# Transformer block with sliding-window attention, mLSTM branch and gated feed-forward

A Trainium2 kernel in Tile, and a series of changes to it. Each change is traced through the code, then its result is given.

The kernel keeps most activations feature-major in 1024-token rows, one `blk` tile per 128 features, and runs attention, an mLSTM over eight chunks of 128 tokens, two gated merges, an output projection and a feed-forward of 22 blocks in groups of two. Most projections split both operands into a high and a low `F32R` part and add three matmuls per term in PSUM; `weights` loads a raw tile by DMA and makes the two parts on ScalarE and VectorE. The large tiles share the `blk` tag with 38 slots, while `wraw`, `whi`, `wlo`, `wk`, `mm` and `aux` are short rings of their own. The kernel writes no semaphores: dependencies between reads and writes of tiles order the engines, and a tile's slot passes on once all its accesses are done.

## The inputs

The reference program's inputs, by name, type and shape:

~~~text
x: float32 [1, 1024, 1024]
norm1_g: float32 [1, 1024]
w_in: float32 [1, 1024, 4360]
conv_w: float32 [1, 4, 512]
conv_b: float32 [1, 512]
i_bias: float32 [1, 4]
f_bias: float32 [1, 4]
mlstm_norm_g: float32 [1, 512]
attn_sinks: float32 [1, 8]
w_attn_branch: float32 [1, 512, 1024]
w_mlstm_branch: float32 [1, 512, 1024]
w_out: float32 [1, 1024, 1024]
norm2_g: float32 [1, 1024]
w_ffn_gate: float32 [1, 1024, 2816]
w_ffn_up: float32 [1, 1024, 2816]
w_ffn_down: float32 [1, 2816, 1024]
final_norm_g: float32 [1024]
~~~

## The kernel

This version passes the check below.

~~~python
from contextlib import ExitStack
import numpy as np
import concourse.bass as bass
import concourse.tile as tile
from concourse import mybir
from concourse._compat import with_exitstack
F32 = mybir.dt.float32
F32R = mybir.dt.float32r
AF = mybir.ActivationFunctionType
ALU = mybir.AluOpType
PSUM = bass.MemoryType.PSUM
P = 128
S = 1024
D = 1024
FF = 2816
KD = D // P
NF = FF // P
NT = S // P
HALF = 512
EPS = 1e-6
BIG = 3.0e38
C_G1, C_G2, C_G3, C_GM, C_CW, C_CB, C_SINK, C_IB, C_FB, C_END = 0, 8, 16, 24, 28, 44, 48, 56, 57, 58
@with_exitstack
def hybrid_block(ctx, tc, xT, par, cst, cmask, abias, w_fm, w_mv, w_br, w_o, w_gu, w_dn, out):
    nc = tc.nc
    V, A, G, T = nc.vector, nc.scalar, nc.gpsimd, nc.tensor
    cp = ctx.enter_context(tc.tile_pool(name="cp", bufs=1))
    sb = ctx.enter_context(tc.tile_pool(name="sb", bufs=1))
    wp = ctx.enter_context(tc.tile_pool(name="wp", bufs=3))
    wk = ctx.enter_context(tc.tile_pool(name="wk", bufs=3))
    sm = ctx.enter_context(tc.tile_pool(name="sm", bufs=2))
    pm = ctx.enter_context(tc.tile_pool(name="pm", bufs=3, space=PSUM))
    pa = ctx.enter_context(tc.tile_pool(name="pa", bufs=5, space=PSUM))
    NB = 38
    def blk(name, dtype=F32, n=1024):
        return sb.tile([P, n], dtype, name=name, tag="blk", bufs=NB)
    def work(name, dtype=F32, n=HALF):
        return wk.tile([P, n], dtype, name=name, tag="wk", bufs=4)
    def mm_ps():
        return pm.tile([P, HALF], F32, name="mm", tag="mm", bufs=3)
    def aux_ps():
        return pa.tile([P, HALF], F32, name="aux", tag="aux", bufs=5)
    def weights(src, n):
        raw = wp.tile([P, n], F32, name="wraw", tag="wraw", bufs=2)
        nc.sync.dma_start(out=raw, in_=src)
        hi = wp.tile([P, n], F32R, name="whi", tag="whi", bufs=3)
        lo = wp.tile([P, n], F32R, name="wlo", tag="wlo", bufs=3)
        A.activation(hi, raw, AF.Copy)
        V.tensor_tensor(lo, raw, hi.bitcast(F32), ALU.subtract)
        return hi, lo
    def product(ps, terms):
        n = len(terms)
        for i, (ah, al, bh, bl) in enumerate(terms):
            T.matmul(ps, ah, bh, start=(i == 0), stop=False)
            T.matmul(ps, ah, bl, start=False, stop=False)
            T.matmul(ps, al, bh, start=False, stop=(i == n - 1))
    prm = cp.tile([P, C_END], F32, name="prm")
    nc.sync.dma_start(out=prm, in_=par)
    idn = cp.tile([P, P], F32, name="idn")
    nc.sync.dma_start(out=idn, in_=cst)
    ones = cp.tile([P, P], F32, name="ones")
    V.memset(ones, 1.0)
    nhalf = cp.tile([P, 8], F32, name="nhalf")
    V.memset(nhalf, -0.5)
    nsink = cp.tile([P, 8], F32, name="nsink")
    V.tensor_scalar(nsink, prm[:, C_SINK:C_SINK + 8], -1.0, None, ALU.mult)
    def rms_rows(ps_ss, n, R_list, col0, nt):
        ms = sm.tile([P, 8], F32, name="ms")
        V.tensor_scalar(ms[:, :nt], ps_ss, 1.0 / n, EPS, ALU.mult, ALU.add)
        rs = sm.tile([P, 8], F32, name="rs")
        G.tensor_tensor(rs[:, :nt], ms[:, :nt], nhalf[:, :nt], ALU.pow)
        for h in range(nt // 4):
            pr = aux_ps()
            for t in range(4):
                i = h * 4 + t
                T.matmul(pr[:, t * P:(t + 1) * P], rs[:, i:i + 1].to_broadcast([P, P]), idn, start=True, stop=True)
            A.activation(R_list[h], pr, AF.Copy)
        return rs
    def by_token(rows_, nt):
        ps = aux_ps()
        for h, r in enumerate(rows_):
            row_ = work("srow")
            V.tensor_copy(row_[0:1, :], r[0:1, :])
            for t in range(4):
                T.matmul(ps[:, h * 4 + t:h * 4 + t + 1], row_[0:1, t * P:(t + 1) * P], ones[0:1, 0:1], start=True, stop=True)
        return ps[:, 0:nt]
    uh, ul, ss1 = [], [], aux_ps()
    sq = []
    for k in range(KD):
        xr = blk("xr")
        nc.sync.dma_start(out=xr, in_=xT[k])
        h_, l_ = blk("uh", F32R), blk("ul", F32R)
        g = prm[:, C_G1 + k:C_G1 + k + 1]
        A.activation(h_, xr, AF.Copy, scale=g)
        V.scalar_tensor_tensor(l_, xr, g, h_.bitcast(F32), ALU.mult, ALU.subtract)
        s_ = blk("xsq")
        A.activation(s_, xr, AF.Square)
        uh.append(h_)
        ul.append(l_)
        sq.append(s_)
    for t in range(NT):
        for k in range(KD):
            T.matmul(ss1[:, t:t + 1], sq[k][:, t * P:(t + 1) * P], ones[:, 0:1], start=(k == 0), stop=(k == KD - 1))
    Rt = cp.tile([P, S], F32, name="Rt", tag="Rt", bufs=1)
    rstd = rms_rows(ss1[:, 0:NT], D, [Rt[:, 0:HALF], Rt[:, HALF:S]], 0, NT)
    rstd1 = cp.tile([P, NT], F32, name="rstd1")
    V.tensor_copy(rstd1, rstd[:, :NT])
    def hs(h):
        return slice(h * HALF, (h + 1) * HALF)
    def proj(wt, act_h, act_l, nk, h):
        ps = mm_ps()
        product(ps, [(wt[0][:, k * P:(k + 1) * P], wt[1][:, k * P:(k + 1) * P], act_h(k, h), act_l(k, h))
                     for k in range(nk)])
        return ps
    u_h = lambda k, h: uh[k][:, hs(h)]
    u_l = lambda k, h: ul[k][:, hs(h)]
    ab = [blk("ab") for _ in range(2)]
    for i in range(2):
        nc.sync.dma_start(out=ab[i], in_=abias[i])
    abv = [a.rearrange("p (h k) -> p h k", h=4) for a in ab]
    qT = []
    for i in range(4):
        wt = weights(w_fm[i], 1024)
        q_ = blk("qT")
        for h in range(2):
            ps = proj(wt, u_h, u_l, KD, h)
            V.scalar_tensor_tensor(q_[:, hs(h)], ps, 0.125, Rt[:, hs(h)], ALU.mult, ALU.mult)
        qT.append(q_)
    wt = weights(w_fm[4], 1024)
    kT = blk("kT")
    for h in range(2):
        ps = proj(wt, u_h, u_l, KD, h)
        V.tensor_tensor(kT[:, hs(h)], ps, Rt[:, hs(h)], ALU.mult)
    wt = weights(w_fm[5], 1024)
    vT = blk("vT")
    vtok = blk("vtok")
    for h in range(2):
        ps = proj(wt, u_h, u_l, KD, h)
        A.activation(vT[:, hs(h)], ps, AF.Copy)
        pt = aux_ps()
        for t in range(4):
            i = h * 4 + t
            T.transpose(pt[:, t * P:(t + 1) * P], vT[:, i * P:(i + 1) * P], idn)
        for t in range(4):
            i = h * 4 + t
            A.activation(vtok[:, i * P:(i + 1) * P], pt[:, t * P:(t + 1) * P], AF.Copy, scale=rstd1[:, i:i + 1])
    oh = [[None, None], [None, None]]
    ol = [[None, None], [None, None]]
    def attn_unit(n, g):
        half, pos = n // 4, (n % 4) * P
        if g == 0 and n % 4 == 0:
            for p in range(2):
                oh[half][p] = blk("oh", F32R)
                ol[half][p] = blk("ol", F32R)
        k0 = 1 if n == 0 else 0
        c0 = k0 * P
        rows = slice(g * 64, g * 64 + 64)
        s_ = blk("s")
        sv = s_.rearrange("p (h k) -> p h k", h=4)
        mx = sm.tile([P, 4], F32, name="mx")
        for p in range(2):
            ps = aux_ps()
            pv = ps.rearrange("p (h k) -> p h k", h=2)
            for i in range(2):
                T.matmul(pv[:, i, c0:256], qT[2 * p + i][rows, n * P:(n + 1) * P],
                         kT[rows, (n - 1) * P + c0:(n + 1) * P], start=True, stop=True)
            for i in range(2):
                hh = 2 * p + i
                V.tensor_tensor_reduce(sv[:, hh, c0:256], pv[:, i, c0:256], abv[g][:, hh, c0:256], 1.0, -BIG,
                                       ALU.add, ALU.max, mx[:, hh:hh + 1])
        sk = slice(g * 4, g * 4 + 4)
        nm = sm.tile([P, 4], F32, name="nm")
        V.scalar_tensor_tensor(nm, mx, -1.0, nsink[:, sk], ALU.mult, ALU.min)
        es = sm.tile([P, 4], F32, name="es")
        V.tensor_tensor(es, nm, nsink[:, sk], ALU.subtract)
        den = sm.tile([P, 4], F32, name="den")
        for hh in range(4):
            A.activation(sv[:, hh, c0:256], sv[:, hh, c0:256], AF.Exp, bias=nm[:, hh:hh + 1], scale=1.0,
                         accum_out=den[:, hh:hh + 1])
        A.activation(es, es, AF.Exp)
        V.tensor_tensor(den, den, es, ALU.add)
        rec = sm.tile([P, 4], F32, name="rec")
        V.reciprocal(rec, den)
        for hh in range(4):
            G.tensor_scalar(sv[:, hh, c0:256], sv[:, hh, c0:256], rec[:, hh:hh + 1], 1.0, ALU.mult, ALU.mult)
        pt_ = blk("pt")
        for kb in range(k0, 2):
            ps = aux_ps()
            for hh in range(4):
                T.transpose(ps[:, hh * P:(hh + 1) * P], sv[:, hh, kb * P:(kb + 1) * P], idn)
            A.activation(pt_[:, kb * HALF:(kb + 1) * HALF], ps, AF.Copy)
        po = aux_ps()
        for kb in range(k0, 2):
            i = n - 1 + kb
            T.matmul(po, vtok[:, i * P:(i + 1) * P], pt_[:, kb * HALF:(kb + 1) * HALF], start=(kb == k0), stop=(kb == 1))
        for p in range(2):
            src = po[rows, p * 256:(p + 1) * 256].rearrange("p (h q) -> p h q", h=2)
            dh = oh[half][p].rearrange("p (h q) -> p h q", h=2)[rows, :, pos:pos + P]
            dl = ol[half][p].rearrange("p (h q) -> p h q", h=2)[rows, :, pos:pos + P]
            A.activation(dh, src, AF.Copy)
            V.tensor_tensor(dl, src, dh.bitcast(F32), ALU.subtract)
    for n in range(NT):
        for g in range(2):
            attn_unit(n, g)
    qk = [[None, None], [None, None]]
    for i in range(4):
        wt = weights(w_fm[6 + i], 1024)
        cr = blk("cr", F32, 1032)
        V.memset(cr[:, 0:3], 0.0)
        for h in range(2):
            ps = proj(wt, u_h, u_l, KD, h)
            V.tensor_tensor(cr[:, 3 + h * HALF:3 + (h + 1) * HALF], ps, Rt[:, hs(h)], ALU.mult)
            acc = work("acc")
            cw = lambda j: prm[:, C_CW + i * 4 + j:C_CW + i * 4 + j + 1]
            V.tensor_scalar(acc, cr[:, h * HALF:h * HALF + HALF], cw(0), None, ALU.mult)
            for j in range(1, 4):
                V.scalar_tensor_tensor(acc, cr[:, h * HALF + j:h * HALF + j + HALF], cw(j), acc, ALU.mult, ALU.add)
            if i % 2 == 0:
                qk[i // 2][h] = blk("qk")
            A.activation(qk[i // 2][h][:, (i % 2) * HALF:(i % 2 + 1) * HALF], acc, AF.Silu,
                         bias=prm[:, C_CB + i:C_CB + i + 1])
    gt = cp.tile([P, 64], F32, name="gt")
    vb = [blk("vb", F32, 1032) for _ in range(4)]
    vbv = [b.rearrange("p (c h v) -> p c h v", c=2, h=4) for b in vb]
    for b in vbv:
        V.memset(b[:, :, :, 128:129], 1.0)
    for grp in range(2):
        ws_ = [weights(w_mv[grp, i], 1040) for i in range(2)]
        for t in range(NT):
            ps = mm_ps()
            n = 0
            for k in range(KD):
                wh, wl = ws_[k // 4]
                cs = slice((k % 4) * 260, (k % 4) * 260 + 260)
                ts = slice(t * P, (t + 1) * P)
                T.matmul(ps[:, 0:260], uh[k][:, ts], wh[:, cs], start=(k == 0), stop=False)
                T.matmul(ps[:, 0:260], uh[k][:, ts], wl[:, cs], start=False, stop=False)
                T.matmul(ps[:, 0:260], ul[k][:, ts], wh[:, cs], start=False, stop=(k == KD - 1))
            A.activation(vbv[t // 2][:, t % 2, grp * 2:grp * 2 + 2, 0:128],
                         ps[:, 0:256].rearrange("p (h v) -> p h v", h=2), AF.Copy, scale=rstd1[:, t:t + 1])
            V.tensor_scalar(gt[:, grp * 32 + t * 4:grp * 32 + t * 4 + 4], ps[:, 256:260], rstd1[:, t:t + 1], None, ALU.mult)
    gb = blk("gb")
    gv = gb.rearrange("p (a t) -> p a t", a=8)
    ga_ = blk("ga_")
    gw = ga_.rearrange("p (a t) -> p a t", a=8)
    r32 = slice(0, 32)
    pg = aux_ps()
    for a in range(2):
        T.transpose(pg[r32, a * P:(a + 1) * P], gt[:, a * 32:(a + 1) * 32], idn)
    ip, f_, na, lf, b_, cz = (gv[r32, a, :] for a in range(6))
    z, wi, enm, wst, nmu, mu = (gw[r32, a, :] for a in range(6))
    V.tensor_scalar(ip, pg[r32, 0:P], prm[r32, C_IB:C_IB + 1], None, ALU.add)
    V.tensor_scalar(f_, pg[r32, P:2 * P], prm[r32, C_FB:C_FB + 1], None, ALU.add)
    V.scalar_tensor_tensor(na, f_, -1.0, f_, ALU.mult, ALU.min)
    A.activation(na, na, AF.Exp)
    A.activation(na, na, AF.Ln, bias=1.0)
    V.scalar_tensor_tensor(lf, f_, 0.0, na, ALU.min, ALU.subtract)
    V.tensor_tensor_scan(b_, ones[r32, :], lf, 0.0, ALU.mult, ALU.add)
    V.tensor_tensor(z, ip, b_, ALU.subtract)
    V.tensor_tensor_scan(cz, z, z, -BIG, ALU.max, ALU.max)
    pc = aux_ps()
    T.matmul(pc[0:1, 0:32], b_[:, P - 1:P], idn[r32, r32], start=True, stop=True)
    T.matmul(pc[0:1, 32:64], cz[:, P - 1:P], idn[r32, r32], start=True, stop=True)
    row = sm.tile([1, 64], F32, name="row", bufs=1)
    V.tensor_copy(row, pc[0:1, 0:64])
    mpr = sm.tile([1, 36], F32, name="mpr", bufs=1)
    V.memset(mpr[:, 0:4], 0.0)
    rv = row.rearrange("p (a c h) -> p a c h", a=2, h=4)
    mv_ = mpr.rearrange("p (c h) -> p c h", h=4)
    for h in range(4):
        V.tensor_tensor_scan(mv_[:, 1:9, h], rv[:, 1, :, h], rv[:, 0, :, h], 0.0, ALU.max, ALU.add)
    pc2 = aux_ps()
    T.matmul(pc2[r32, 0:1], mpr[0:1, 0:32], ones[0:1, 0:1], start=True, stop=True)
    mp = sm.tile([32, 1], F32, name="mp", bufs=1)
    V.tensor_copy(mp, pc2[r32, 0:1])
    V.tensor_scalar(mu, cz, mp, None, ALU.max)
    V.tensor_scalar(nmu, mu, -1.0, None, ALU.mult)
    A.activation(wi, mu, AF.Exp, bias=mp, scale=-1.0)
    V.tensor_tensor(na, b_, mu, ALU.add)
    A.activation(enm, na, AF.Exp, scale=-1.0)
    A.activation(wst, z, AF.Exp, bias=nmu[:, P - 1:P], scale=1.0)
    V.tensor_scalar(wst, wst, 0.125, None, ALU.mult)
    dg = sm.tile([32, 32], F32, name="dg", bufs=1)
    V.tensor_scalar(dg, idn[r32, r32], wi[:, P - 1:P], None, ALU.mult)
    pt = aux_ps()
    for a in range(4):
        T.transpose(pt[:, a * 32:(a + 1) * 32], gw[r32, a, :], idn[r32, r32])
    T.matmul(pt[:, 128:160], ones[r32, :], dg, start=True, stop=True)
    gtok = cp.tile([P, 160], F32, name="gtok")
    V.tensor_copy(gtok, pt[:, 0:160])
    tz, twi, tenm, tws, tdec = (gtok[:, a * 32:(a + 1) * 32] for a in range(5))
    mb = blk("mb")
    nc.sync.dma_start(out=mb[:, 0:HALF], in_=cmask)
    mbr = blk("mbr", F32R)
    V.tensor_copy(mbr[:, 0:HALF], mb[:, 0:HALF])
    V.tensor_copy(mbr[:, HALF:HALF + P], idn)
    hT = [[None, None], [None, None]]
    C = None
    for c in range(NT):
        half, pos = c // 4, (c % 4) * P
        if c % 4 == 0:
            for p in range(2):
                hT[half][p] = blk("hT")
        vc = vbv[c // 2][:, c % 2]
        q_, k_ = qk[0][half], qk[1][half]
        hd = lambda t_, h: t_[(h % 2) * 64:(h % 2) * 64 + 64, (h // 2) * HALF + pos:(h // 2) * HALF + pos + P]
        col = lambda t_, h: t_[:, c * 4 + h:c * 4 + h + 1]
        col4 = lambda t_: t_[:, c * 4:c * 4 + 4]
        slot = lambda h: slice(((h % 2) * 2 + h // 2) * P, ((h % 2) * 2 + h // 2 + 1) * P)
        pw = aux_ps()
        T.matmul(pw, mbr[:, HALF:HALF + P], mbr[:, 0:HALF], start=True, stop=False)
        for h in range(4):
            j = c * 4 + h
            T.matmul(pw[:, slot(h)], idn[r32, j:j + 1].to_broadcast([32, P]), nmu, start=False, stop=(h == 3))
        w_ = work("w")
        for h in range(4):
            A.activation(w_[:, slot(h)], pw[:, slot(h)], AF.Exp, bias=col(tz, h), scale=1.0)
        sw = work("sw")
        for e in range(2):
            psc = aux_ps()
            for i in range(2):
                h = 2 * i + e
                T.matmul(psc[:, i * P:(i + 1) * P], hd(k_, h), hd(q_, h), start=True, stop=True)
            es_ = slice(e * 256, e * 256 + 256)
            V.scalar_tensor_tensor(sw[:, es_], psc[:, 0:256], 0.125, w_[:, es_], ALU.mult, ALU.mult)
        num = wk.tile([P, 4, 129], F32, name="num", bufs=2)
        if c > 0:
            for e in range(2):
                pq = aux_ps()
                pqv = pq[:, 0:258].rearrange("p (h v) -> p h v", h=2)
                for i in range(2):
                    h = 2 * i + e
                    T.matmul(pqv[:, i], hd(q_, h), C[e * 64:e * 64 + 64, i], start=True, stop=True)
                for i in range(2):
                    h = 2 * i + e
                    A.activation(num[:, h], pqv[:, i], AF.Copy, scale=col(twi, h))
        for p in range(2):
            pn = aux_ps()
            pnv = pn[:, 0:258].rearrange("p (h v) -> p h v", h=2)
            for i in range(2):
                h = 2 * p + i
                T.matmul(pnv[:, i], sw[:, slot(h)], vc[:, h], start=True, stop=True)
            if c == 0:
                V.tensor_copy(num[:, 2 * p:2 * p + 2], pnv)
            else:
                V.tensor_tensor(num[:, 2 * p:2 * p + 2], pnv, num[:, 2 * p:2 * p + 2], ALU.add)
        den = sm.tile([P, 4], F32, name="mden")
        V.scalar_tensor_tensor(den, num[:, :, 128], -1.0, num[:, :, 128], ALU.mult, ALU.max)
        V.tensor_tensor(den, den, col4(tenm), ALU.max)
        V.reciprocal(den, den)
        ssq = sm.tile([P, 4], F32, name="mss")
        junk = work("junk")
        for h in range(4):
            A.activation(junk[:, h * P:(h + 1) * P], num[:, h, 0:128], AF.Square, scale=den[:, h:h + 1],
                         accum_out=ssq[:, h:h + 1])
        V.tensor_scalar(ssq, ssq, 1.0 / 128, EPS, ALU.mult, ALU.add)
        G.tensor_tensor(ssq, ssq, nhalf[:, 0:4], ALU.pow)
        V.tensor_tensor(den, den, ssq, ALU.mult)
        hn = work("hn")
        for h in range(4):
            G.tensor_scalar(hn[:, h * P:(h + 1) * P], num[:, h, 0:128], den[:, h:h + 1], 1.0, ALU.mult, ALU.mult)
        ph = aux_ps()
        for h in range(4):
            T.transpose(ph[:, h * P:(h + 1) * P], hn[:, h * P:(h + 1) * P], idn)
        for p in range(2):
            A.activation(hT[half][p].rearrange("p (h t) -> p h t", h=2)[:, :, pos:pos + P],
                         ph[:, p * 256:(p + 1) * 256].rearrange("p (h t) -> p h t", h=2), AF.Copy)
        if c < NT - 1:
            pk = aux_ps()
            for p in range(2):
                T.transpose(pk[:, p * P:(p + 1) * P], k_[:, p * HALF + pos:p * HALF + pos + P], idn)
            kw = work("kw")
            V.tensor_tensor(kw[:, 0:256].rearrange("p (h d) -> p h d", h=4),
                            pk[:, 0:256].rearrange("p (h d) -> p h d", h=4),
                            col4(tws).unsqueeze(2).to_broadcast([P, 4, 64]), ALU.mult)
            Cn = wk.tile([P, 2, 129], F32, name="C", bufs=2)
            for p in range(2):
                pcc = aux_ps()
                pcv = pcc[:, 0:258].rearrange("p (h v) -> p h v", h=2)
                for i in range(2):
                    T.matmul(pcv[:, i], kw[:, p * P:(p + 1) * P], vc[:, 2 * p + i], start=True, stop=True)
                for i in range(2):
                    r = slice(i * 64, i * 64 + 64)
                    if C is None:
                        V.tensor_copy(Cn[r, p], pcv[r, i])
                    else:
                        V.scalar_tensor_tensor(Cn[r, p], C[r, p], col(tdec, 2 * p + i)[r], pcv[r, i], ALU.mult, ALU.add)
            C = Cn
    def pair_view(b):
        return b.rearrange("p (h t) -> p h t", h=2)
    def gate(wt, h):
        ps = proj(wt, u_h, u_l, KD, h)
        sg = work("sg")
        V.tensor_tensor(sg, ps, Rt[:, hs(h)], ALU.mult)
        A.activation(sg, sg, AF.Sigmoid)
        return sg
    mg = []
    for j in range(KD):
        wt = weights(w_fm[10 + j], 1024)
        wy = weights(w_br[j], HALF)
        m_ = blk("mg")
        for h in range(2):
            sg = gate(wt, h)
            py = proj(wy, lambda k, hh: pair_view(oh[hh][k // 2])[:, k % 2], lambda k, hh: pair_view(ol[hh][k // 2])[:, k % 2], 4, h)
            V.tensor_tensor(m_[:, hs(h)], py, sg, ALU.mult)
        mg.append(m_)
    hh_ = [[None, None], [None, None]]
    hl_ = [[None, None], [None, None]]
    for i in range(4):
        wt = weights(w_fm[18 + i], 1024)
        for h in range(2):
            if i % 2 == 0:
                hh_[h][i // 2] = blk("hh", F32R)
                hl_[h][i // 2] = blk("hl", F32R)
            sg = gate(wt, h)
            V.scalar_tensor_tensor(sg, pair_view(hT[h][i // 2])[:, i % 2], prm[:, C_GM + i:C_GM + i + 1], sg, ALU.mult, ALU.mult)
            a_, b2 = pair_view(hh_[h][i // 2])[:, i % 2], pair_view(hl_[h][i // 2])[:, i % 2]
            A.activation(a_, sg, AF.Copy)
            V.tensor_tensor(b2, sg, a_.bitcast(F32), ALU.subtract)
    mh, ml = [], []
    for j in range(KD):
        wt = weights(w_fm[22 + j], 1024)
        wy = weights(w_br[8 + j], HALF)
        a_, b2 = blk("mh", F32R), blk("ml", F32R)
        for h in range(2):
            sg = gate(wt, h)
            py = proj(wy, lambda k, hh: pair_view(hh_[hh][k // 2])[:, k % 2], lambda k, hh: pair_view(hl_[hh][k // 2])[:, k % 2], 4, h)
            V.tensor_tensor(sg, py, sg, ALU.mult)
            V.tensor_tensor(sg, sg, mg[j][:, hs(h)], ALU.add)
            A.activation(a_[:, hs(h)], sg, AF.Copy)
            V.tensor_tensor(b2[:, hs(h)], sg, a_[:, hs(h)].bitcast(F32), ALU.subtract)
        mh.append(a_)
        ml.append(b2)
    x2, fh, fl = [], [], []
    ss2 = [aux_ps(), aux_ps()]
    for j in range(KD):
        wt = weights(w_o[j], 1024)
        x_ = blk("x2")
        nc.sync.dma_start(out=x_, in_=xT[j])
        a_, b2 = blk("fh", F32R), blk("fl", F32R)
        g = prm[:, C_G2 + j:C_G2 + j + 1]
        for h in range(2):
            ps = proj(wt, lambda k, hh: mh[k][:, hs(hh)], lambda k, hh: ml[k][:, hs(hh)], KD, h)
            V.tensor_tensor(x_[:, hs(h)], ps, x_[:, hs(h)], ALU.add)
            A.activation(a_[:, hs(h)], x_[:, hs(h)], AF.Copy, scale=g)
            V.scalar_tensor_tensor(b2[:, hs(h)], x_[:, hs(h)], g, a_[:, hs(h)].bitcast(F32), ALU.mult, ALU.subtract)
            s_ = work("sq2")
            A.activation(s_, x_[:, hs(h)], AF.Square)
            T.matmul(ss2[h][0:1, :], ones[:, 0:1], s_, start=(j == 0), stop=(j == KD - 1))
        x2.append(x_)
        fh.append(a_)
        fl.append(b2)
    R2 = cp.tile([P, S], F32, name="R2", tag="Rt", bufs=1)
    rms_rows(by_token(ss2, NT), D, [R2[:, 0:HALF], R2[:, HALF:S]], 0, NT)
    f_h = lambda k, h: fh[k][:, hs(h)]
    f_l = lambda k, h: fl[k][:, hs(h)]
    GRP = 2
    NG = NF // GRP
    def gate_up(gi):
        res = []
        for i in range(GRP):
            wg = weights(w_gu[(gi * GRP + i) * 2], 1024)
            wu = weights(w_gu[(gi * GRP + i) * 2 + 1], 1024)
            a_, b2 = blk("gh", F32R), blk("gl", F32R)
            for h in range(2):
                pg_ = proj(wg, f_h, f_l, KD, h)
                sg = work("sg")
                V.tensor_tensor(sg, pg_, R2[:, hs(h)], ALU.mult)
                A.activation(sg, sg, AF.Silu)
                pu = proj(wu, f_h, f_l, KD, h)
                hu = work("hu")
                V.tensor_tensor(hu, pu, R2[:, hs(h)], ALU.mult)
                V.tensor_tensor(hu, hu, sg, ALU.mult)
                A.activation(a_[:, hs(h)], hu, AF.Copy)
                V.tensor_tensor(b2[:, hs(h)], hu, a_[:, hs(h)].bitcast(F32), ALU.subtract)
            res.append((a_, b2))
        return res
    def down(gi, res, after=None):
        wd = []
        for i in range(GRP):
            raw = wp.tile([P, 1024], F32, name="wraw", tag="wraw", bufs=2)
            nc.sync.dma_start(out=raw, in_=w_dn[gi * GRP + i])
            a_, b2 = blk("dh", F32R), blk("dl", F32R)
            A.activation(a_, raw, AF.Copy)
            V.tensor_tensor(b2, raw, a_.bitcast(F32), ALU.subtract)
            wd.append((a_, b2))
        for h in range(2):
            for j in range(KD):
                ps = mm_ps()
                js = slice(j * P, (j + 1) * P)
                product(ps, [(wd[i][0][:, js], wd[i][1][:, js], res[i][0][:, hs(h)], res[i][1][:, hs(h)]) for i in range(GRP)])
                V.tensor_tensor(x2[j][:, hs(h)], ps, x2[j][:, hs(h)], ALU.add)
                if after is not None:
                    after(h, j)
    ss3 = [None, None]
    R3 = blk("R3")
    def after(h, j):
        if j == 0:
            ss3[h] = aux_ps()
        s_ = work("sq3")
        A.activation(s_, x2[j][:, hs(h)], AF.Square)
        T.matmul(ss3[h][0:1, :], ones[:, 0:1], s_, start=(j == 0), stop=(j == KD - 1))
        if j == KD - 1:
            rms_rows(by_token([ss3[h]], 4), D, [R3[:, hs(h)]], 0, 4)
            for i in range(KD):
                V.scalar_tensor_tensor(x2[i][:, hs(h)], x2[i][:, hs(h)], prm[:, C_G3 + i:C_G3 + i + 1], R3[:, hs(h)], ALU.mult, ALU.mult)
                nc.sync.dma_start(out=out[i][:, hs(h)], in_=x2[i][:, hs(h)])
    prev = gate_up(0)
    for gi in range(NG):
        nxt = gate_up(gi + 1) if gi + 1 < NG else None
        down(gi, prev, after if gi == NG - 1 else None)
        prev = nxt
def _layout(i):
    f = np.float32
    a = {k: np.asarray(v) for k, v in i.items()}
    x = a["x"][0]
    xT = np.ascontiguousarray(x.T).reshape(KD, P, S)
    par = np.zeros((P, C_END), f)
    par[:, C_G1:C_G1 + 8] = a["norm1_g"][0].reshape(8, P).T
    par[:, C_G2:C_G2 + 8] = a["norm2_g"][0].reshape(8, P).T
    par[:, C_G3:C_G3 + 8] = a["final_norm_g"].reshape(8, P).T
    par[:, C_GM:C_GM + 4] = a["mlstm_norm_g"][0].reshape(4, P).T
    par[:, C_CW:C_CW + 16] = a["conv_w"][0].reshape(4, 4, P).transpose(2, 1, 0).reshape(P, 16)
    par[:, C_CB:C_CB + 4] = a["conv_b"][0].reshape(4, P).T
    par[:, C_SINK:C_SINK + 8] = a["attn_sinks"][0][None, :]
    par[0:32, C_IB] = np.tile(a["i_bias"][0], 8)
    par[0:32, C_FB] = np.tile(a["f_bias"][0], 8)
    cst = np.eye(P, dtype=f)
    si, ti = np.arange(P)[:, None], np.arange(P)[None, :]
    cmask = np.tile(np.where(si <= ti, 0.0, -1.0e30).astype(f), (1, 4))
    dist = (np.arange(P)[:, None] - np.arange(2 * P)[None, :] + P)
    valid = (dist >= 0) & (dist < P)
    slopes = np.exp2(-8.0 * np.arange(1, 9, dtype=f) / 8).astype(f)
    ab = np.stack([np.where(valid, -(sl * dist.astype(f)), -BIG).astype(f) for sl in slopes])
    abias = ab.reshape(2, 4, P, 256).transpose(0, 2, 1, 3).reshape(2, P, 1024)
    def cols(w):
        K, N = w.shape
        return np.ascontiguousarray(w.reshape(K // P, P, N // P, P).transpose(2, 1, 0, 3)).reshape(N // P, P, K)
    w = a["w_in"][0]
    aq = w[:, 0:512].reshape(D, 2, 4, 64).transpose(0, 2, 1, 3).reshape(D, 512)
    w_fm = cols(np.concatenate([aq, w[:, 512:1280], w[:, 2312:3336], w[:, 1792:2304], w[:, 3336:4360]], axis=1))
    mv = w[:, 1280:1792]
    g0 = np.concatenate([mv[:, 0:256], w[:, 2304:2308]], axis=1)
    g1 = np.concatenate([mv[:, 256:512], w[:, 2308:2312]], axis=1)
    w_mv = np.stack([g.reshape(2, 4, P, 260).transpose(0, 2, 1, 3).reshape(2, P, 1040) for g in (g0, g1)])
    wa = a["w_attn_branch"][0].reshape(2, 4, 64, D).transpose(1, 0, 2, 3).reshape(512, D)
    w_br = np.concatenate([cols(wa), cols(a["w_mlstm_branch"][0])], axis=0)
    w_o = cols(a["w_out"][0])
    w_gu = np.stack([cols(a["w_ffn_gate"][0]), cols(a["w_ffn_up"][0])], axis=1).reshape(2 * NF, P, D)
    w_dn = a["w_ffn_down"][0].reshape(NF, P, D)
    return [xT, par, cst, cmask, abias, w_fm, w_mv, w_br, w_o, w_gu, w_dn]
_NAMES = ["xT", "par", "cst", "cmask", "abias", "w_fm", "w_mv", "w_br", "w_o", "w_gu", "w_dn"]
def kernel(**inputs):
    import concourse.bacc as _bacc
    from concourse.bass_utils import run_bass_kernel_spmd as _run
    nc = _bacc.Bacc("TRN2", target_bir_lowering=False, num_devices=1)
    arrays, args = {}, []
    for name, arr in zip(_NAMES, _layout(inputs)):
        arr = np.ascontiguousarray(arr)
        arrays[f"in_{name}_dram"] = arr
        args.append(nc.dram_tensor(f"in_{name}_dram", arr.shape, mybir.dt.from_np(arr.dtype), kind="ExternalInput").ap())
    args.append(nc.dram_tensor("out_0_dram", (KD, P, S), F32, kind="ExternalOutput").ap())
    with tile.TileContext(nc) as tc:
        hybrid_block(tc, *args)
    r = _run(nc, [arrays], core_ids=[0])
    got = np.asarray(r.results[0]["out_0_dram"]).reshape(D, S)
    return np.ascontiguousarray(got.T).reshape(1, S, D)
~~~

## The check

Each version is built for the chip and then run in the instruction-level simulator with its race detector on. The run must end, and the outputs must be finite and agree with the reference within bounds. A version can fail by a data race (a PSUM bank conflict among them), a semaphore race, a deadlock, NaN or inf, wrong values, a read of memory that it has not written, or a refusal by the build. The simulator fills memory that was never written with NaN and refuses most reads of bytes that still belong to an earlier tile. Tile gives a tile its slot at its first write; tiles of one tag take their slots in the order in which the code first writes them, while other ready work may be reordered; a deadlock over slots is found when the kernel is built.

## Change 1, to the kernel above

~~~diff
--- before.py
+++ after.py
@@ -31,7 +31,8 @@
     sm = ctx.enter_context(tc.tile_pool(name="sm", bufs=2))
     pm = ctx.enter_context(tc.tile_pool(name="pm", bufs=3, space=PSUM))
     pa = ctx.enter_context(tc.tile_pool(name="pa", bufs=5, space=PSUM))
-    NB = 38
+    NB = 36
+    WR = 3
     def blk(name, dtype=F32, n=1024):
         return sb.tile([P, n], dtype, name=name, tag="blk", bufs=NB)
     def work(name, dtype=F32, n=HALF):
@@ -41,7 +42,7 @@
     def aux_ps():
         return pa.tile([P, HALF], F32, name="aux", tag="aux", bufs=5)
     def weights(src, n):
-        raw = wp.tile([P, n], F32, name="wraw", tag="wraw", bufs=2)
+        raw = wp.tile([P, n], F32, name="wraw", tag="wraw", bufs=WR)
         nc.sync.dma_start(out=raw, in_=src)
         hi = wp.tile([P, n], F32R, name="whi", tag="whi", bufs=3)
         lo = wp.tile([P, n], F32R, name="wlo", tag="wlo", bufs=3)
@@ -205,16 +206,18 @@
     qk = [[None, None], [None, None]]
     for i in range(4):
         wt = weights(w_fm[6 + i], 1024)
-        cr = blk("cr", F32, 1032)
-        V.memset(cr[:, 0:3], 0.0)
+        cr = blk("cr")
         for h in range(2):
             ps = proj(wt, u_h, u_l, KD, h)
-            V.tensor_tensor(cr[:, 3 + h * HALF:3 + (h + 1) * HALF], ps, Rt[:, hs(h)], ALU.mult)
+            V.tensor_tensor(cr[:, hs(h)], ps, Rt[:, hs(h)], ALU.mult)
             acc = work("acc")
             cw = lambda j: prm[:, C_CW + i * 4 + j:C_CW + i * 4 + j + 1]
-            V.tensor_scalar(acc, cr[:, h * HALF:h * HALF + HALF], cw(0), None, ALU.mult)
-            for j in range(1, 4):
-                V.scalar_tensor_tensor(acc, cr[:, h * HALF + j:h * HALF + j + HALF], cw(j), acc, ALU.mult, ALU.add)
+            V.tensor_scalar(acc, cr[:, hs(h)], cw(3), None, ALU.mult)
+            for j in range(2, -1, -1):
+                lag = 3 - j
+                z0 = lag if h == 0 else 0
+                V.scalar_tensor_tensor(acc[:, z0:], cr[:, h * HALF + z0 - lag:(h + 1) * HALF - lag], cw(j), acc[:, z0:],
+                                       ALU.mult, ALU.add)
             if i % 2 == 0:
                 qk[i // 2][h] = blk("qk")
             A.activation(qk[i // 2][h][:, (i % 2) * HALF:(i % 2 + 1) * HALF], acc, AF.Silu,
@@ -222,8 +225,6 @@
     gt = cp.tile([P, 64], F32, name="gt")
     vb = [blk("vb", F32, 1032) for _ in range(4)]
     vbv = [b.rearrange("p (c h v) -> p c h v", c=2, h=4) for b in vb]
-    for b in vbv:
-        V.memset(b[:, :, :, 128:129], 1.0)
     for grp in range(2):
         ws_ = [weights(w_mv[grp, i], 1040) for i in range(2)]
         for t in range(NT):
@@ -238,6 +239,7 @@
                 T.matmul(ps[:, 0:260], ul[k][:, ts], wh[:, cs], start=False, stop=(k == KD - 1))
             A.activation(vbv[t // 2][:, t % 2, grp * 2:grp * 2 + 2, 0:128],
                          ps[:, 0:256].rearrange("p (h v) -> p h v", h=2), AF.Copy, scale=rstd1[:, t:t + 1])
+            V.tensor_scalar(vbv[t // 2][:, t % 2, grp * 2:grp * 2 + 2, 128], ps[:, 0:2], 1.0, 1.0, ALU.max, ALU.min)
             V.tensor_scalar(gt[:, grp * 32 + t * 4:grp * 32 + t * 4 + 4], ps[:, 256:260], rstd1[:, t:t + 1], None, ALU.mult)
     gb = blk("gb")
     gv = gb.rearrange("p (a t) -> p a t", a=8)
@@ -289,10 +291,10 @@
     gtok = cp.tile([P, 160], F32, name="gtok")
     V.tensor_copy(gtok, pt[:, 0:160])
     tz, twi, tenm, tws, tdec = (gtok[:, a * 32:(a + 1) * 32] for a in range(5))
-    mb = blk("mb")
-    nc.sync.dma_start(out=mb[:, 0:HALF], in_=cmask)
-    mbr = blk("mbr", F32R)
-    V.tensor_copy(mbr[:, 0:HALF], mb[:, 0:HALF])
+    mb = wp.tile([P, HALF], F32, name="mb", tag="wraw", bufs=WR)
+    nc.sync.dma_start(out=mb, in_=cmask)
+    mbr = cp.tile([P, HALF + P], F32R, name="mbr")
+    V.tensor_copy(mbr[:, 0:HALF], mb)
     V.tensor_copy(mbr[:, HALF:HALF + P], idn)
     hT = [[None, None], [None, None]]
     C = None
@@ -435,13 +437,14 @@
     ss2 = [aux_ps(), aux_ps()]
     for j in range(KD):
         wt = weights(w_o[j], 1024)
+        xr = wp.tile([P, 1024], F32, name="xr2", tag="wraw", bufs=WR)
+        nc.sync.dma_start(out=xr, in_=xT[j])
         x_ = blk("x2")
-        nc.sync.dma_start(out=x_, in_=xT[j])
         a_, b2 = blk("fh", F32R), blk("fl", F32R)
         g = prm[:, C_G2 + j:C_G2 + j + 1]
         for h in range(2):
             ps = proj(wt, lambda k, hh: mh[k][:, hs(hh)], lambda k, hh: ml[k][:, hs(hh)], KD, h)
-            V.tensor_tensor(x_[:, hs(h)], ps, x_[:, hs(h)], ALU.add)
+            V.tensor_tensor(x_[:, hs(h)], ps, xr[:, hs(h)], ALU.add)
             A.activation(a_[:, hs(h)], x_[:, hs(h)], AF.Copy, scale=g)
             V.scalar_tensor_tensor(b2[:, hs(h)], x_[:, hs(h)], g, a_[:, hs(h)].bitcast(F32), ALU.mult, ALU.subtract)
             s_ = work("sq2")
@@ -478,7 +481,7 @@
     def down(gi, res, after=None):
         wd = []
         for i in range(GRP):
-            raw = wp.tile([P, 1024], F32, name="wraw", tag="wraw", bufs=2)
+            raw = wp.tile([P, 1024], F32, name="wraw", tag="wraw", bufs=WR)
             nc.sync.dma_start(out=raw, in_=w_dn[gi * GRP + i])
             a_, b2 = blk("dh", F32R), blk("dl", F32R)
             A.activation(a_, raw, AF.Copy)
~~~

The change cuts `blk` to 36 slots and gives `wraw` three, moves `mb`, `mbr` and the `xT[j]` reload out of `blk`, rewrites the convolution without padding, and fills the ones column of `vb` by clamping. Two things are to be checked: whether 36 `blk` slots suffice for every first write through the `mh`/`ml` loop, and whether the clamp of `ps[:, 0:2]` leaves exactly 1.0 in column 128.

At the `mh`/`ml` loop `uh`, `ul`, `hh_` and `hl_` hold 24 slots and `mg` eight; the `mg` loop before it needed at most 16 + 8 + 4 + 8 = 36. Each `mg[j]` ends with the two additions into `sg`, and four `wk` slots hold `sg` for passes `j` and `j + 1`. So `mg[j + 1]` is also free before `ml[j]` must be written, and pass 4 needs 24 + 2 + 10 = 36.

In pass 5 `ml[5]` is the 37th. `sg` then holds passes 5 and 6, and three `mm` tiles take pass 7's first gate, branch product and second gate, the last read of `uh` and `ul`. Sixteen slots come free. In the `w_o` loop `fl[6]` is the 37th tile beside `mh` and `ml`; pass 6's additions write `x2[6]`, the 35th, and release `xr` and their `mm` tiles, so pass 7's products run and end `mh` and `ml`. The feed-forward needs 24 + 8 + 4 = 36. In bytes, two `blk` slots return 8,256, while `wraw` and `mbr` take 4,160 + 2,560.

`ps[:, 0:2]` holds finished, finite sums. `ALU.max` with 1.0 and then `ALU.min` with 1.0 give exactly 1.0. Each (`grp`, `t`) writes two heads of one chunk, so column 128 is complete before `vc[:, h]` is read. In the convolution `z0 - lag` is never negative in half 0.

Verdict: it passes the check.

Result: the version passed the check.

## Change 2, on top of change 1

~~~diff
--- before.py
+++ after.py
@@ -291,10 +291,10 @@
     gtok = cp.tile([P, 160], F32, name="gtok")
     V.tensor_copy(gtok, pt[:, 0:160])
     tz, twi, tenm, tws, tdec = (gtok[:, a * 32:(a + 1) * 32] for a in range(5))
-    mb = wp.tile([P, HALF], F32, name="mb", tag="wraw", bufs=WR)
-    nc.sync.dma_start(out=mb, in_=cmask)
-    mbr = cp.tile([P, HALF + P], F32R, name="mbr")
-    V.tensor_copy(mbr[:, 0:HALF], mb)
+    mb = blk("mb")
+    nc.sync.dma_start(out=mb[:, 0:HALF], in_=cmask)
+    mbr = blk("mbr", F32R)
+    V.tensor_copy(mbr[:, 0:HALF], mb[:, 0:HALF])
     V.tensor_copy(mbr[:, HALF:HALF + P], idn)
     hT = [[None, None], [None, None]]
     C = None
@@ -437,14 +437,13 @@
     ss2 = [aux_ps(), aux_ps()]
     for j in range(KD):
         wt = weights(w_o[j], 1024)
-        xr = wp.tile([P, 1024], F32, name="xr2", tag="wraw", bufs=WR)
-        nc.sync.dma_start(out=xr, in_=xT[j])
         x_ = blk("x2")
+        nc.sync.dma_start(out=x_, in_=xT[j])
         a_, b2 = blk("fh", F32R), blk("fl", F32R)
         g = prm[:, C_G2 + j:C_G2 + j + 1]
         for h in range(2):
             ps = proj(wt, lambda k, hh: mh[k][:, hs(hh)], lambda k, hh: ml[k][:, hs(hh)], KD, h)
-            V.tensor_tensor(x_[:, hs(h)], ps, xr[:, hs(h)], ALU.add)
+            V.tensor_tensor(x_[:, hs(h)], ps, x_[:, hs(h)], ALU.add)
             A.activation(a_[:, hs(h)], x_[:, hs(h)], AF.Copy, scale=g)
             V.scalar_tensor_tensor(b2[:, hs(h)], x_[:, hs(h)], g, a_[:, hs(h)].bitcast(F32), ALU.mult, ALU.subtract)
             s_ = work("sq2")
~~~

The change puts `mb` and `mbr` back into `blk` and loads `xT[j]` by DMA straight into `x_`, while `blk` stays at 36 slots. Two things are to be checked: whether `mb`, `mbr` and then `hT` find slots beside the `blk` tiles still live there, and whether each `x_`, `a_` and `b2` gets a slot while `mh` and `ml` are still read.

When `mb` is loaded, `uh` and `ul` hold 16 slots, `oh` and `ol` eight, `qk` four, `vb` four and `ga_` one, since the chunk loop reads `nmu`. `gb` has its last read earlier, in `A.activation(enm, na, AF.Exp, scale=-1.0)`. So `mb` is the 34th live tile and `mbr` the 35th. `mb` ends with its copy into `mbr`, and the first two `hT` tiles make 36. At `c = 4` two `qk` and two `vb` tiles are finished, so the second pair makes 34.

In the `w_o` loop `mh` and `ml` hold 16 and each pass adds three, 34 after `j = 5`. `x2[6]` and `fh[6]` fill 36 and `fl[6]` waits. The additions of pass 6 need only `x_` and `ps`, so they release their `mm` tiles. Pass 7's two products then run in two of three `mm` tiles and end the reads of `mh` and `ml`. Sixteen slots come free for `fl[6]` and the three tiles of pass 7. Each addition reads `x_` after the DMA that fills it.

Verdict: it passes the check.

Result: the version passed the check.

## Change 3, on top of change 1

~~~diff
--- before.py
+++ after.py
@@ -444,7 +444,7 @@
         g = prm[:, C_G2 + j:C_G2 + j + 1]
         for h in range(2):
             ps = proj(wt, lambda k, hh: mh[k][:, hs(hh)], lambda k, hh: ml[k][:, hs(hh)], KD, h)
-            V.tensor_tensor(x_[:, hs(h)], ps, xr[:, hs(h)], ALU.add)
+            V.tensor_tensor(x_[:, hs(h)], ps, x_[:, hs(h)], ALU.add)
             A.activation(a_[:, hs(h)], x_[:, hs(h)], AF.Copy, scale=g)
             V.scalar_tensor_tensor(b2[:, hs(h)], x_[:, hs(h)], g, a_[:, hs(h)].bitcast(F32), ALU.mult, ALU.subtract)
             s_ = work("sq2")
~~~

The change makes the residual addition read `x_` instead of `xr`, leaving the allocation of `xr` and its DMA from `xT[j]` in place. Two things are to be checked: whether `x_[:, hs(h)]` holds `xT[j]` when the addition reads it, and whether the `wraw` slot taken by `xr` is handed on correctly to the next `weights` call.

`x_ = blk("x2")` has no write ahead of `V.tensor_tensor(x_[:, hs(h)], ps, x_[:, hs(h)], ALU.add)`. The only load of `xT[j]` in this loop goes to `xr`, and no line reads `xr`. The tile therefore gets its slot at the addition itself, and the same instruction takes those bytes as an input.

All 36 slots have been in use before. Among those free at `j = 0` are some of the slots that `uh` kept until the last gates of the `mh`/`ml` loop. The first addition reads `x2` bytes that nothing wrote as `x2` and that still belong to an earlier tile, such as one of `uh`, which the simulator refuses. A chip would be harmed as well: old activations would replace the residual in `x2`, `fh` and `fl`.

The `wraw` slot raises no fault. The DMA is the sole access to `xr`, so the slot is released when that DMA completes, and a later `weights` call takes it in code order.

Verdict: it reads memory that it has not written, or goes out of bounds.

Result: the version read memory that it had not written, or went out of bounds.

~~~text
RuntimeError: Attempt to read data for sbuf tensor x2_4721 (id: 506) accessed memory that's potentially conflicting with
  - uh_89 (line 37, id: 12)
~~~

## Change 4, on top of change 2

~~~diff
--- before.py
+++ after.py
@@ -31,8 +31,7 @@
     sm = ctx.enter_context(tc.tile_pool(name="sm", bufs=2))
     pm = ctx.enter_context(tc.tile_pool(name="pm", bufs=3, space=PSUM))
     pa = ctx.enter_context(tc.tile_pool(name="pa", bufs=5, space=PSUM))
-    NB = 36
-    WR = 3
+    NB = 38
     def blk(name, dtype=F32, n=1024):
         return sb.tile([P, n], dtype, name=name, tag="blk", bufs=NB)
     def work(name, dtype=F32, n=HALF):
@@ -42,7 +41,7 @@
     def aux_ps():
         return pa.tile([P, HALF], F32, name="aux", tag="aux", bufs=5)
     def weights(src, n):
-        raw = wp.tile([P, n], F32, name="wraw", tag="wraw", bufs=WR)
+        raw = wp.tile([P, n], F32, name="wraw", tag="wraw", bufs=2)
         nc.sync.dma_start(out=raw, in_=src)
         hi = wp.tile([P, n], F32R, name="whi", tag="whi", bufs=3)
         lo = wp.tile([P, n], F32R, name="wlo", tag="wlo", bufs=3)
@@ -225,6 +224,8 @@
     gt = cp.tile([P, 64], F32, name="gt")
     vb = [blk("vb", F32, 1032) for _ in range(4)]
     vbv = [b.rearrange("p (c h v) -> p c h v", c=2, h=4) for b in vb]
+    for b in vbv:
+        V.memset(b[:, :, :, 128:129], 1.0)
     for grp in range(2):
         ws_ = [weights(w_mv[grp, i], 1040) for i in range(2)]
         for t in range(NT):
@@ -239,7 +240,6 @@
                 T.matmul(ps[:, 0:260], ul[k][:, ts], wh[:, cs], start=False, stop=(k == KD - 1))
             A.activation(vbv[t // 2][:, t % 2, grp * 2:grp * 2 + 2, 0:128],
                          ps[:, 0:256].rearrange("p (h v) -> p h v", h=2), AF.Copy, scale=rstd1[:, t:t + 1])
-            V.tensor_scalar(vbv[t // 2][:, t % 2, grp * 2:grp * 2 + 2, 128], ps[:, 0:2], 1.0, 1.0, ALU.max, ALU.min)
             V.tensor_scalar(gt[:, grp * 32 + t * 4:grp * 32 + t * 4 + 4], ps[:, 256:260], rstd1[:, t:t + 1], None, ALU.mult)
     gb = blk("gb")
     gv = gb.rearrange("p (a t) -> p a t", a=8)
@@ -480,7 +480,7 @@
     def down(gi, res, after=None):
         wd = []
         for i in range(GRP):
-            raw = wp.tile([P, 1024], F32, name="wraw", tag="wraw", bufs=WR)
+            raw = wp.tile([P, 1024], F32, name="wraw", tag="wraw", bufs=2)
             nc.sync.dma_start(out=raw, in_=w_dn[gi * GRP + i])
             a_, b2 = blk("dh", F32R), blk("dl", F32R)
             A.activation(a_, raw, AF.Copy)
~~~

The change restores 38 `blk` slots and two `wraw` slots, removes `WR`, and sets the ones column of `vb` by a memset before the projections instead of a clamp after each. Two things are to be checked: whether column 128 of each `vb` head still holds 1.0 after both `grp` passes, and whether every remaining `wraw` request uses two slots that are released in time for the next load.

`V.memset(b[:, :, :, 128:129], 1.0)` writes column 128 of all eight (`c`, `h`) entries in each of the four `vb` tiles, and it is each tile's first write. The two `grp` passes of eight `t` then write only `0:128` of heads `grp * 2:grp * 2 + 2`. No other line writes `vb`, so `vc[:, h]` reaches the chunk loop with its 1.0 intact. At the memset 16 + 8 + 4 + 4 = 32 of 38 slots are taken by tiles with reads to come, so a last `cr` still fits beside them.

The `wraw` requests left are those of `weights` and `down`, both with `bufs=2`; `mb` and `x_` are `blk` tiles. In `weights` the raw tile ends with the copy to `hi` and the subtraction into `lo`. Besides the DMA, these wait only for slots of `whi` and `wlo`, which have three each, while no loop body uses more than two pairs at once.

In `down` the two raw tiles wait for `dh` and `dl`. `x2`, `fh` and `fl` hold 24, two generations of `gh`/`gl` eight, and these four make 36 of 38, so no later load is needed to free them.

Verdict: it passes the check.

Result: the version passed the check.
